# A change to a kernel

A Trainium2 kernel in Tile. Each change is traced through the code before it is run; then its result is given, and at the end why.

## The inputs

From the reference program:

~~~python
D_MODEL = 1024
BATCH = 1
SEQ = 256
DEPTH = 1
HEAD_DIM = 64
DIL_GROUPS = ((128, 1), (512, 4), (2048, 16))
A_HEADS_PER_GROUP = 4
A_HEADS = A_HEADS_PER_GROUP * len(DIL_GROUPS)
A_OUT = A_HEADS_PER_GROUP * HEAD_DIM
B_HEADS = 4
B_V_DIM = 2 * HEAD_DIM
B_OUT = B_HEADS * B_V_DIM
C_HEADS = 4
C_OUT = C_HEADS * HEAD_DIM
IDX_HEADS = 8
IDX_DIM = 64
TOPK_MAX = 256
D_FF = 2816
NUM_BUCKETS = 32
MAX_DISTANCE = 2048
BIAS_HEADS = A_HEADS + B_HEADS + C_HEADS
Q_BLOCK = 128
RMS_EPS = 1e-6
A_QKV_COLS = 3 * A_HEADS * HEAD_DIM
B_QK_COLS = 4 * B_HEADS * HEAD_DIM
B_V_COLS = B_HEADS * B_V_DIM
C_COLS = C_HEADS * HEAD_DIM + 2 * HEAD_DIM
IDX_COLS = IDX_HEADS * IDX_DIM + IDX_DIM + IDX_HEADS
GATE_COLS = 3 * D_MODEL
N_IN = A_QKV_COLS + B_QK_COLS + B_V_COLS + C_COLS + IDX_COLS + GATE_COLS
CTX_LEN = 256
GRID_W = 64
HY_WIDTH = 512
HY_BANDS = 16
HY_EMB = 2 * HY_BANDS + 1
HY_FILTER_ORDER = 64
HY_DECAY_TARGET = 1e-2
HY_DECAY_SHORT = 0.3
HY_DECAY_LONG = 1.5
def setup_inputs(seed=0):
    out = dict(first_inputs(seed))
    for name, value in second_inputs(seed + 1).items():
        if name != "x":
            out[name + "_2"] = value
    return out
def setup_inputs(seed=0):
    import zlib
    import numpy as np
    out = dict(_drawn_inputs(seed))
    spreads = {}
    factors = {'diff_lambda': 3.464,
     'hy_conv_b_2': 3.187,
     'hy_ffn_b1_2': 4.201,
     'hy_ffn_b2_2': 2.736,
     'hy_freq_2': 7.518,
     'rw_ln_b_2': 7.163}
    for name, (base, spread) in spreads.items():
        noise = np.random.default_rng([zlib.crc32(name.encode()), seed]).standard_normal(out[name].shape)
        drawn = base * np.exp(spread * noise) if base else spread * noise
        out[name] = jnp.asarray(drawn.astype(out[name].dtype))
    for name, factor in factors.items():
        out[name] = (out[name] * factor).astype(out[name].dtype)
    return out
~~~

## The kernel

This version passes the check below. Parts that the changes do not touch are left out, as marked.

~~~python
import math
from contextlib import ExitStack
import numpy as np
import concourse.bacc as bacc
import concourse.bass as bass
import concourse.tile as tile
from concourse import mybir
from concourse.bass_utils import run_bass_kernel_spmd as _run
F32 = mybir.dt.float32
F32R = mybir.dt.float32r
I32 = mybir.dt.int32
ALU = mybir.AluOpType
AF = mybir.ActivationFunctionType
AX = mybir.AxisListType
T = 256
D = 1024
KC = 8
DFF = 2816
# ... lines 19 to 23 left out
C_A, C_BQK, C_BV, C_C, C_IDX, C_GATE = 0, 2304, 3328, 3840, 4224, 4808
HYW = 512
RW0 = 1536
G2 = 3328
# ... lines 28 to 34 stand in the diff
               ("rk", 4), ("hyb", 4), ("n1pre", 8), ("qkg", 6), ("dnorm", 1), ("freq", 1), ("b1", 1),
               ("b2", 1)):
    PP_COLS[_n] = (_o, _o + _w)
    _o += _w
PP_W = _o
def _shape_constants():
    f32 = np.float32
    c = {}
    c["ident"] = np.eye(128, dtype=f32)
# ... lines 44 to 49 left out
    oh = np.zeros((32, 384), f32)
    for i in range(384):
        oh[bucket[max(dist[i], 0)], i] = 1.0
    c["onehot"] = oh
# ... lines 54 to 108 left out
    A = {}
# ... lines 110 to 112 left out
        A[name] = nc.dram_tensor(name, tuple(arr.shape), F32, kind="ExternalInput").ap()
# ... lines 114 to 141 left out
def _body(nc, tc, ctx, A, out):
    V, S, G, PE = nc.vector, nc.scalar, nc.gpsimd, nc.tensor
    PSUM = bass.MemoryType.PSUM
    keep = ctx.enter_context(tc.tile_pool(name="keep", bufs=1))
    small = ctx.enter_context(tc.tile_pool(name="small", bufs=4))
    dense = ctx.enter_context(ExitStack())
    hpool = dense.enter_context(tc.tile_pool(name="hpool", bufs=1))
    wraw = dense.enter_context(tc.tile_pool(name="wraw", bufs=4))
    wsp = dense.enter_context(tc.tile_pool(name="wsp", bufs=2))
    psM = ctx.enter_context(tc.tile_pool(name="psM", bufs=4, space=PSUM))
    psT = ctx.enter_context(tc.tile_pool(name="psT", bufs=2, space=PSUM))
    psX = ctx.enter_context(tc.tile_pool(name="psX", bufs=2, space=PSUM))
    dram = ctx.enter_context(tc.tile_pool(name="dram", bufs=1, space=bass.MemoryType.DRAM))
    def consts(name, shape, src=None, eng=None):
        t = keep.tile(list(shape), F32, name=name)
        (eng or S).dma_start(t, src if src is not None else A[name])
        return t
    xt = []
    for t in range(2):
        x_t = keep.tile([128, D], F32, name=f"x{t}")
        nc.sync.dma_start(x_t, A["x"][t * 128:(t + 1) * 128, :])
        xt.append(x_t)
    ident = consts("ident", [128, 128])
    pp = consts("pp", [128, PP_W])
    def P(name, i=0, n=1):
        a = PP_COLS[name][0]
        return pp[:, a + i:a + i + n]
    def bcast_row(pool, name, src, eng=None, **kw):
        n = src.shape[-1]
# ... lines 171 to 184 stand in the diff
            else:
                V.tensor_tensor(q, y, y, op=ALU.mult)
                V.tensor_tensor(q, q, h, op=ALU.mult)
            V.scalar_tensor_tensor(r if it == 2 else y, q, -1.5, y, op0=ALU.add, op1=ALU.mult)
        return r
    def mean_sq(x_ap, junk):
        ss = small.tile([128, 1], F32, name="ssq")
        n = x_ap.shape[-1]
        S.activation(junk, x_ap, AF.Square, scale=1.0 / math.sqrt(n), accum_out=ss)
        return ss
# ... lines 195 to 204 stand in the diff
    def wsplit(src, a, b):
        raw = wraw.tile([128, 1024], F32, name="wraw")
        rv = raw[:, :a * b].rearrange("p (a b) -> p a b", a=a)
        nc.sync.dma_start(rv, src.rearrange("(k p) n -> p k n", p=128))
        wh = wsp.tile([128, 1024], F32R, name="wh")[:, :a * b].rearrange("p (a b) -> p a b", a=a)
        wl = wsp.tile([128, 1024], F32R, name="wl")[:, :a * b].rearrange("p (a b) -> p a b", a=a)
        split(wh, wl, rv)
        return [(wh[:, j, :], wl[:, j, :]) for j in range(a)]
    def proj_tok(hT, w, kc, n0, n):
        hh, hl = hT
        ps = [psM.tile([128, 512], F32, name="mm")[:, :n] for _ in range(2)]
        for k0 in range(0, kc, 2):
            parts = wsplit(w[k0 * 128:(k0 + 2) * 128, n0:n0 + n], 2, n)
            for j, (wh, wl) in enumerate(parts):
                k = k0 + j
                for t in range(2):
                    sl = slice(t * 128, (t + 1) * 128)
                    PE.matmul(ps[t], hh[:, k, sl], wh, start=(k == 0), stop=False)
                    PE.matmul(ps[t], hh[:, k, sl], wl, start=False, stop=False)
                    PE.matmul(ps[t], hl[:, k, sl], wh, start=False, stop=(k == kc - 1))
        return ps
    def proj_feat_acc(o, parts, hT, k0, bank0):
        hh, hl = hT
        for j, (wh, wl) in enumerate(parts):
# ... lines 229 to 236 left out
    def proj_feat(hT, w, n0, n, take):
        mm = [psM.tile([128, 512], F32, name="mm") for _ in range((n + 255) // 256)]
# ... lines 239 to 248 left out
    def norm_T(xn, xs, gain_bc):
        hh, hl = new_hT()
        for t in range(2):
            rs = rsqrt(mean_sq(xs[t], xn[t]), 128, 1, 1e-6)
# ... lines 253 to 256 left out
    def ffn(xs, gain, wg, wu, wd, hooks):
        with ExitStack() as fx:
            tmp = fx.enter_context(tc.tile_pool(name="ffn_t", bufs=2))
            big = fx.enter_context(tc.tile_pool(name="ffn_b", bufs=1))
            gbc = bcast_row(tmp, "gbc", gain, bufs=1)
            nk = DFF // 128
            hid = big.tile([128, nk, T], F32, name="hid")
            hf = hid.rearrange("p a b -> p (a b)")
            hT = norm_T([hf[:, t * D:(t + 1) * D] for t in range(2)], xs, gbc)
            hooks.get(-1, lambda: None)()
            for n0 in range(0, DFF, 256):
                mm = [psM.tile([128, 512], F32, name="mm") for _ in range(2)]
# ... lines 269 to 274 left out
                S.activation(th, mm[0], AF.Tanh, scale=0.5)
                V.scalar_tensor_tensor(th, th, 1.0, mm[0], op0=ALU.add, op1=ALU.mult)
                V.tensor_tensor(hf[:, n0 * 2:n0 * 2 + 512], th, mm[1], op=ALU.mult)
                hooks.get(n0 // 256, lambda: None)()
            acc = [[psM.tile([128, 512], F32, name="mm") for _ in range(2)] for _ in range(2)]
            for k0 in range(0, nk, 2):
                fh = tmp.tile([128, 2, T], F32R, name="fh")
                fl = tmp.tile([128, 2, T], F32R, name="fl")
                split(fh, fl, hid[:, k0:k0 + 2, :])
                for j in range(2):
                    k = k0 + j
                    (wh, wl), = wsplit(wd[k * 128:(k + 1) * 128, :], 1, D)
                    for t in range(2):
                        sl = slice(t * 128, (t + 1) * 128)
                        for nh in range(2):
                            ns = slice(nh * 512, nh * 512 + 512)
                            PE.matmul(acc[t][nh], fh[:, j, sl], wh[:, ns], start=(k == 0), stop=False)
                            PE.matmul(acc[t][nh], fh[:, j, sl], wl[:, ns], start=False, stop=False)
                        for nh in range(2):
                            ns = slice(nh * 512, nh * 512 + 512)
                            PE.matmul(acc[t][nh], fl[:, j, sl], wh[:, ns], start=False, stop=(k == nk - 1))
            for t in range(2):
# ... lines 297 to 302 stand in the diff
            with tc.tile_pool(name="at_n", bufs=1) as nt:
# ... lines 304 to 325 stand in the diff
            dl = bcast_row(tmp, "dl", A["diff_lambda"].rearrange("a b -> (a b)"), bufs=1)
            dp = tmp.tile([128, 2, 64], F32, name="dp", bufs=1)
            dlv = dl.rearrange("p (a b c) -> p a b c", a=2, b=2)
            V.tensor_tensor(dp, dlv[:, :, 0, :], dlv[:, :, 1, :], op=ALU.mult)
# ... lines 330 to 335 left out
            gqk = tmp.tile([128, 3], F32, name="gqk", bufs=1)
            gv = P("qkg", 0, 6).rearrange("p (a b) -> p a b", b=2)
            V.scalar_tensor_tensor(gqk, gv[:, :, 0], 0.125, gv[:, :, 1], op0=ALU.mult, op1=ALU.mult)
            dump("hmixT", hT[0].bitcast(F32).rearrange("p a b -> p (a b)"))
# ... lines 340 to 348 stand in the diff
                return ap.unsqueeze(2).to_broadcast([ap.shape[0], ap.shape[1], n])
            def scaled(dst, ps, rs):
                V.tensor_tensor(v3(dst), v3(ps), bc(rs, 64), op=ALU.mult)
            tcount = [0]
            def evac_copy(dst, src):
                tcount[0] += 1
                if tcount[0] % 2:
# ... lines 356 to 395 stand in the diff
                S.activation(lg, lg, AF.Exp, bias=nm, accum_out=sm)
                ri = small.tile([128, 1], F32, name="ri")
                V.reciprocal(ri, sm)
# ... lines 399 to 410 stand in the diff
                nk = 128 * (t + 1)
                sl = slice(t * 128, (t + 1) * 128)
                acc = tmp.tile([128, 256], F32, name="isc")[:, :nk]
                for i in range(4):
                    hs = (i, i + 2) if i < 2 else (i + 2, i + 4)
                    r = slice((i % 2) * 64, (i % 2) * 64 + 64)
                    ps = psX.tile([128, 2, 256], F32, name="px")
                    for j, h in enumerate(hs):
                        PE.matmul(ps[:, j, :nk], qiT[r, h // 2, sl], kiT[r, :nk], start=True, stop=True)
                    rl = tmp.tile([128, 2, 256], F32, name="rl")
                    S.activation(rl[:, :, :nk], ps[:, :, :nk], AF.Relu, scale=0.125)
                    for j, h in enumerate(hs):
                        V.scalar_tensor_tensor(acc, rl[:, j, :nk], wi[:, t, h:h + 1],
                                               causal[:, 256 - nk:] if h == 0 else acc,
                                               op0=ALU.mult, op1=ALU.add)
                for r in range(8):
                    m8 = small.tile([128, 8], F32, name="m8")
                    V.max(m8, acc)
                    V.match_replace(acc, m8, acc, GONE)
                V.tensor_scalar(acc, acc, -2e38, NEG, op0=ALU.is_gt, op1=ALU.mult)
                for e in range(2):
                    ps = psX.tile([128, 2, 256], F32, name="px")
                    r = slice(e * 64, e * 64 + 64)
                    for pr in range(2):
                        PE.matmul(ps[:, pr, :nk], cqT[r, pr, sl], ckT[r, :nk], start=True, stop=True)
                    for pr in range(2):
                        h = 2 * pr + e
                        lg = tmp.tile([128, 768], F32, name="lgs")[:, :nk]
# ... lines 439 to 469 stand in the diff
                for h in range(4):
                    r = slice((h % 2) * 64, (h % 2) * 64 + 64)
                    ps = psX.tile([128, 2, 256], F32, name="px")
                    for m in range(2):
                        PE.matmul(ps[:, m, :nk], bqT[r, m * 2 + h // 2, sl], bkT[r, m * 2 + h // 2, :nk],
                                  start=True, stop=True)
                    ws = []
                    for m in range(2):
                        lg = tmp.tile([128, 768], F32, name="lgs")[:, :nk]
# ... lines 479 to 486 stand in the diff
                    V.scalar_tensor_tensor(l0, l1, r1, l0, op0=ALU.mult, op1=ALU.add)
                    po = psX.tile([128, 512], F32, name="px")[:, :128]
                    pv(l0, nk // 128, lambda j: bv[:, j, h * 128:h * 128 + 128], po)
# ... lines 490 to 550 stand in the diff
                for h in range(4):
                    lg = tmp.tile([128, 768], F32, name="lgs")[:, :3 * nk]
                    mx = small.tile([128, 3], F32, name="mx3")
                    for g in range(3):
                        hd = g * 4 + h
                        r = slice((hd % 2) * 64, (hd % 2) * 64 + 64)
                        ps = psX.tile([128, 512], F32, name="px")
                        PE.matmul(ps[:, :nk], aqT[r, hd // 2, sl], akT[r, hd // 2, :nk], start=True, stop=True)
                        V.tensor_tensor_reduce(lg[:, g * nk:(g + 1) * nk], ps[:, :nk], bias_of(t, hd, nk),
# ... lines 560 to 575 stand in the diff
                dump(f"oC{t}", oC[t])
            yT = new_hT()
            for t in range(2):
                sl = slice(t * 128, (t + 1) * 128)
                transposes(lambda j0, k, ps: split(yT[0][:, j0:j0 + k, sl], yT[1][:, j0:j0 + k, sl], ps), y[t], KC)
            for nh in range(2):
                ns = slice(nh * 512, nh * 512 + 512)
                po = proj_tok(yT, A["w_out"], KC, nh * 512, 512)
                for t in range(2):
                    V.scalar_tensor_tensor(xs[t][:, ns], po[t], 0.5, xs[t][:, ns], op0=ALU.mult, op1=ALU.add)
    mfm = keep.tile([128, 2, 2, KC], F32, name="mfm")
    mrows = dram.tile([12, 512], F32, name="mrows")
    def modulation(side, blocks):
        with ExitStack() as fx:
            tmp = fx.enter_context(tc.tile_pool(name="md_t", bufs=1, side=side))
# ... lines 591 to 593 left out
            S.activation(th, cr, AF.Tanh, scale=0.5)
            V.tensor_scalar(th, th, 0.5, 0.5, op0=ALU.mult, op1=ALU.add)
            V.tensor_tensor(cr, cr, th, op=ALU.mult)
            pt = psT.tile([128, 4, 128], F32, name="tr")
            PE.transpose(pt[:, 0, :16], cr, ident[:16, :16])
# ... lines 599 to 603 left out
            for b in blocks:
# ... lines 605 to 608 left out
                ps = psX.tile([128, 512], F32, name="px")
# ... lines 610 to 622 left out
                pt = psT.tile([128, 4, 128], F32, name="tr")
# ... lines 624 to 635 left out
    def norm_mod_T(tmp, xs, r, hT=None, tag="nm_u"):
        hh, hl = hT or new_hT()
        for t in range(2):
            xn = tmp.tile([128, D], F32, name="xn")
            rs = rsqrt(mean_sq(xs[t], xn), 128, 1, 1e-6)
            V.tensor_scalar(xn, xs[t], rs, None, op0=ALU.mult)
            sl = slice(t * 128, (t + 1) * 128)
            def put(j0, k, ps):
                u = tmp.tile([128, 4, 128], F32, name="nm_u", tag=tag)
                for j in range(k):
                    c = j0 + j
                    V.tensor_scalar(u[:, j, :], ps[:, j, :], mfm[:, r, 0, c:c + 1], mfm[:, r, 1, c:c + 1],
                                    op0=ALU.mult, op1=ALU.add)
                split(hh[:, j0:j0 + k, sl], hl[:, j0:j0 + k, sl], u)
# ... lines 650 to 676 left out
    def mix_take(c, z, j):
        def take(ci, ps):
            zz, jj = z(ci), j + ci
            V.tensor_scalar(zz, ps, c["mu01"][:, jj:jj + 1], None, op0=ALU.mult)
            V.scalar_tensor_tensor(zz[:, 1:T], ps[:, 0:T - 1], P("mu", jj), zz[:, 1:T], op0=ALU.mult, op1=ALU.add)
            V.scalar_tensor_tensor(zz[:, 0:T - 1], ps[:, 1:T], P("mu", 14 + jj), zz[:, 0:T - 1],
                                   op0=ALU.mult, op1=ALU.add)
        return take
    def rwkv(rp, c, zr, zk, zv, zl, S0):
# ... lines 686 to 695 left out
            ps = psT.tile([128, 4, 128], F32, name="tr")
# ... lines 697 to 705 left out
        ssp = psX.tile([128, 512], F32, name="px")
# ... lines 707 to 710 left out
        rs = rsqrt(ssp[:, 0:16], 128, 16, 1e-24, op=ALU.max)
        rst_ = psT.tile([128, 4, 128], F32, name="tr")
# ... lines 713 to 718 left out
        for p2 in range(2):
            ps = psX.tile([128, 2, T], F32, name="px")
# ... lines 721 to 729 left out
        AR, TB, W = {}, {}, {}
# ... lines 731 to 733 left out
        psY = [psM.tile([128, 512], F32, name="mm") for _ in range(2)] if emit else None
# ... lines 735 to 743 left out
                ps = psX.tile([128, 4, HT], F32, name="px")
# ... lines 745 to 750 left out
                ps = psX.tile([128, 4, HT], F32, name="px")
# ... lines 752 to 804 left out
                        ps = psX.tile([128, 512], F32, name="px")[:, :4 * w].rearrange("p (q w) -> p q w", w=w)
# ... lines 806 to 823 left out
                ps = psT.tile([128, 512], F32, name="tr")
# ... lines 825 to 835 left out
                    ps = psT.tile([128, 4, 128], F32, name="tr")
# ... lines 837 to 843 left out
        mx = rp.tile([128, 32, 32], F32, name="mx", tag="sq")
# ... lines 845 to 877 left out
        ps = psX.tile([128, 16, 32], F32, name="px")
# ... lines 879 to 887 left out
        ps = psX.tile([128, 16, 32], F32, name="px")
# ... lines 889 to 921 left out
                pu = psT.tile([128, 512], F32, name="tr")
# ... lines 923 to 932 left out
            pz = psT.tile([128, 512], F32, name="tr")
# ... lines 934 to 942 left out
                ps = psX.tile([128, 4, 128], F32, name="px")
# ... lines 944 to 962 left out
        G.tensor_tensor(kms, kms, zr, op=ALU.mult)
# ... lines 964 to 966 left out
    def context_states(side):
        with ExitStack() as fx:
            tmp = fx.enter_context(tc.tile_pool(name="cx_t", bufs=1, side=side))
            c = rw_consts(tmp)
            zk = tmp.tile([128, 4, T], F32, name="zk")
            zv = tmp.tile([128, 4, T], F32, name="zv")
            zl = tmp.tile([128, T], F32, name="zl")
            with tc.tile_pool(name="cx_p", bufs=1, side=side) as t2:
                cx = [t2.tile([128, D], F32, name=f"ctx{t}") for t in range(2)]
                for t in range(2):
                    S.dma_start(cx[t], A["ctx_2"][t * 128:(t + 1) * 128, :])
                hT = norm_mod_T(t2, cx, 1, [t2.tile([128, KC, T], F32R, name=nm) for nm in ("chh", "chl")])
                w = A["w_in_2"]
                proj_feat(hT, w, RW0 + 512, 512, mix_take(c, lambda i: zk[:, i, :], 4))
                proj_feat(hT, w, RW0 + 1024, 512, mix_take(c, lambda i: zv[:, i, :], 8))
                proj_feat(hT, w, RW0 + 1536, 128, mix_take(c, lambda i: zl, 12))
            rp = fx.enter_context(tc.tile_pool(name="cx", bufs=1, side=side))
            S_, _, _, _ = rwkv(rp, c, None, zk, zv, zl, None)
            for d in range(2):
                dump(f"Sctx{d}", S_[d].rearrange("p a b c -> p (a b c)"))
                S.dma_start(Sctx[d], S_[d].rearrange("p a b c -> p (a b c)"))
    def load_kc(pool, name, src, kc, eng=None):
# ... lines 989 to 1007 left out
                ps = psX.tile([128, 512], F32, name="px")
# ... lines 1009 to 1035 left out
                p0 = psX.tile([128, 512], F32, name="px")
                PE.matmul(p0, h2[:, sl], w3[:, 0:512], start=True, stop=True)
                p1 = psX.tile([128, 512], F32, name="px")
# ... lines 1039 to 1047 left out
            psn = psX.tile([128, 512], F32, name="px")
# ... lines 1049 to 1053 left out
                ps = psX.tile([128, 512], F32, name="px")
# ... lines 1055 to 1060 left out
            ps = psX.tile([128, 512], F32, name="px")
# ... lines 1062 to 1069 left out
            def take(ci, ps):
                z, j = u[i][:, ci, :], i * 4 + ci
                S.activation(z, ps, AF.Identity, scale=P("convw", 12 + j), bias=P("convb", j))
                V.scalar_tensor_tensor(z[:, 1:T], ps[:, 0:T - 1], P("convw", j), z[:, 1:T],
                                       op0=ALU.mult, op1=ALU.add)
                V.scalar_tensor_tensor(z[:, 0:T - 1], ps[:, 1:T], P("convw", 24 + j), z[:, 0:T - 1],
                                       op0=ALU.mult, op1=ALU.add)
# ... lines 1077 to 1080 left out
        G.tensor_tensor(z, u[2], u[1], op=ALU.mult)
        zt = tmp.tile([128, 2, HYW], F32, name="zt", tag="u1")
        for t in range(2):
            ps = psM.tile([128, 512], F32, name="mm")
# ... lines 1085 to 1090 left out
            zf = [psM.tile([128, 512], F32, name="mm") for _ in range(2)]
# ... lines 1092 to 1104 left out
        for p2 in range(2):
            ps = psM.tile([128, 2, T], F32, name="mm")
# ... lines 1107 to 1121 left out
        for nh in range(2):
# ... lines 1123 to 1125 left out
    def mixer2(xs, spec, dft, spx):
# ... lines 1127 to 1131 left out
        with ExitStack() as fx:
            with ExitStack() as f2:
# ... lines 1134 to 1150 left out
                rp = f2.enter_context(tc.tile_pool(name="rw", bufs=1))
# ... lines 1152 to 1180 left out
                bon = psX.tile([128, 512], F32, name="px")
# ... lines 1182 to 1190 left out
                    pg = psX.tile([128, 512], F32, name="px")
# ... lines 1192 to 1242 left out
    def moe(xs):
        with ExitStack() as fx:
# ... lines 1245 to 1250 left out
            with ExitStack() as f2:
# ... lines 1252 to 1269 left out
                for t in range(2):
                    sl = slice(t * 128, (t + 1) * 128)
                    rs = rsqrt(mean_sq(xs[t], h2[t]), 128, 1, 1e-6)
# ... lines 1273 to 1276 left out
                    ps = psX.tile([128, 512], F32, name="px")
                    for k in range(KC):
                        PE.matmul(ps[:, :NE], h2T[:, k, sl], rw[:, k, :], start=(k == 0), stop=(k == KC - 1))
                    mx = small.tile([128, 1], F32, name="mx")
# ... lines 1281 to 1286 left out
                    pt = psT.tile([128, 4, 128], F32, name="tr")
# ... lines 1288 to 1298 left out
                on = t1.tile([NE, T], F32, name="on")
# ... lines 1300 to 1303 left out
                pt = psT.tile([128, 4, 128], F32, name="tr")
# ... lines 1305 to 1313 left out
                    ps = psX.tile([128, 512], F32, name="px")
# ... lines 1315 to 1321 left out
                for t in range(2):
                    V.tensor_tensor(ph[:, t], ph[:, t], aff[:, t, :].unsqueeze(2).to_broadcast([128, NE, CAP]), op=ALU.mult)
                    for e0 in range(0, NE, 4):
                        pt = psT.tile([128, 4, 128], F32, name="tr")
# ... lines 1326 to 1331 left out
            acc = [[psM.tile([128, 512], F32, name="mm") for _ in range(2)] for _ in range(2)]
# ... lines 1333 to 1337 left out
            for e in range(NE):
# ... lines 1339 to 1341 left out
                    ps = psX.tile([128, 512], F32, name="px")
# ... lines 1343 to 1352 left out
                pt = psT.tile([128, 4, 128], F32, name="tr")
# ... lines 1354 to 1360 left out
                for nh in range(2):
                    ns = slice(nh * 512, nh * 512 + 512)
                    ps = psT.tile([128, 512], F32, name="tr")
                    for q in range(4):
                        for g in range(4):
                            PE.matmul(ps[32 * g:32 * g + 32, :], hid[:, q, 32 * g:32 * g + 32],
                                      w2t[q][g // 2][:, g % 2, ns], start=(q == 0), stop=(q == 3),
                                      skip_group_check=True)
                    S.activation(ye[:, nh, :], ps, AF.Copy)
# ... lines 1370 to 1373 left out
            for t in range(2):
                mo = tmp.tile([128, D], F32, name="mo", bufs=1)
                for nh in range(2):
                    S.activation(mo[:, nh * 512:nh * 512 + 512], acc[t][nh], AF.Copy)
                dump(f"moe{t}", mo)
                jk = tmp.tile([128, D], F32, name="jk", bufs=1)
                rs = rsqrt(mean_sq(mo, jk), 128, 1, 1e-6)
                V.scalar_tensor_tensor(mo, mo, rs, m5p, op0=ALU.mult, op1=ALU.mult)
# ... lines 1382 to 1388 stand in the diff
    attention(xt)
    mark("attn")
    for t in range(2):
        dump(f"x2{t}", xt[t])
    spx = ExitStack()
    spec = []
    def filter_and_modulation():
        sp = spx.enter_context(tc.tile_pool(name="sp", bufs=1, side="right"))
        spec.append(sp.tile([128, 2, 2, HYW], F32, name="spec"))
        spec.append(load_kc(sp, "dft", A["dft"], 2))
        hyena_filter(spec[0], spec[1], "right")
        modulation("right", (1, 2))
# ... lines 1401 to 1405 left out
    dense.close()
# ... lines 1407 to 1418 left out
~~~

## The check

Each version is built for the chip and then run in the instruction-level simulator with its race detector on. The run must end, and the outputs must be finite and agree with the reference within bounds. A version can fail by a data race, a semaphore race, a deadlock, NaN or inf, wrong values, a read of memory that it has not written, or a refusal by the build. The simulator fills memory that was never written with NaN and refuses most reads of bytes that still belong to an earlier tile. Tile gives a tile its slot at its first write; tiles of one tag take their slots in the order in which the code first writes them, while other ready work may be reordered; a deadlock over slots is found when the kernel is built. The race detector takes semaphore waits and drains, with what follows from them, as order. Queue order serves between TensorE's matmuls and transposes, except in the row-tile case below; on another engine it does not order a compute instruction's write after an earlier compute instruction's read, whatever the distance. It also counts as data races, when nothing orders them, two engines on one PSUM bank and 32-partition quadrant, reads included; two matmuls from different row tiles of one tiling mode into one bank and quadrant; and two Pool instructions in which different Q7 cores both read or both write the same 16 partitions, the cores being counted from each operand's start partition. A wait on an engine's compute instruction covers its earlier compute instructions. Most reads of SBUF or PSUM bytes last written under another tensor's name are refused, padding included.

## Change 1, to the kernel above

~~~diff
--- before.py
+++ after.py
@@ -28,7 +28,7 @@
 DEC = math.exp(-0.5)
 CH = 64
 NCH = T // CH
-HOOK1 = 3
+HOOK1 = 2
 PP_COLS = {}
 _o = 0
 for _n, _w in (("convw", 36), ("convb", 12), ("mu", 28), ("w0", 8), ("a0", 8), ("kk", 4), ("ka", 4),
@@ -171,14 +171,14 @@
         t = pool.tile([128, n], F32, name=name, **kw)
         (eng or S).dma_start(t, src.rearrange("(o n) -> o n", o=1).to_broadcast([128, n]))
         return t
-    def rsqrt(ss, p, n, eps, op=ALU.add):
-        h = small.tile([128, n], F32, name="rsz")[:p]
+    def rsqrt(ss, p, n, eps, op=ALU.add, pool=None):
+        h = (pool or small).tile([128, n], F32, name="rsz")[:p]
         V.tensor_scalar(h, ss, float(eps), 0.5, op0=op, op1=ALU.mult)
-        yi = small.tile([128, n], I32, name="rsi")[:p]
+        yi = (pool or small).tile([128, n], I32, name="rsi")[:p]
         V.tensor_scalar(yi, h.bitcast(I32), -0.5, 1597463007.0 - 2.0 ** 22 - 2.0 ** 31, op0=ALU.mult, op1=ALU.add)
         y = yi.bitcast(F32)
-        q = small.tile([128, n], F32, name="rsq")[:p]
-        r = small.tile([128, n], F32, name="rsr")[:p]
+        q = (pool or small).tile([128, n], F32, name="rsq")[:p]
+        r = (pool or small).tile([128, n], F32, name="rsr")[:p]
         for it in range(3):
             if n == 1:
                 V.tensor_scalar(q, y, y, h, op0=ALU.mult, op1=ALU.mult)
@@ -195,10 +195,10 @@
     def split(dst_h, dst_l, src):
         S.activation(dst_h, src, AF.Copy)
         V.tensor_tensor(dst_l, src, dst_h.bitcast(F32), op=ALU.subtract)
-    def transposes(dst_fn, src, n):
+    def transposes(dst_fn, src, n, dense=True):
         for j0 in range(0, n, 4):
             k = min(4, n - j0)
-            ps = psT.tile([128, 4, 128], F32, name="tr")
+            ps = psM.tile([128, 4, 128], F32, name="mm") if dense else psT.tile([128, 4, 128], F32, name="tr")
             for j in range(k):
                 PE.transpose(ps[:, j, :], src[:, (j0 + j) * 128:(j0 + j + 1) * 128], ident)
             dst_fn(j0, k, ps[:, :k, :])
@@ -297,6 +297,21 @@
                 for nh in range(2):
                     ns = slice(nh * 512, nh * 512 + 512)
                     V.scalar_tensor_tensor(xs[t][:, ns], acc[t][nh], 0.25, xs[t][:, ns], op0=ALU.mult, op1=ALU.add)
+    skew = dram.tile([20, 128, 384], F32, name="skew")
+    def bias_rows():
+        with tc.tile_pool(name="br", bufs=1, side="right") as tmp:
+            onehot = tmp.tile([32, 384], F32, name="onehot")
+            S.dma_start(onehot, A["onehot"])
+            bmask = tmp.tile([20, 384], F32, name="bmask")
+            S.dma_start(bmask, A["biasmask"])
+            table = tmp.tile([32, 20], F32, name="table")
+            S.dma_start(table, A["rel_bias"])
+            pb = psX.tile([128, 512], F32, name="px")
+            PE.matmul(pb[:20, :384], table, onehot, start=True, stop=True)
+            V.tensor_tensor(bmask, pb[:20, :384], bmask, op=ALU.add)
+            bd = dram.tile([20, 384], F32, name="bd")
+            G.dma_start(bd, bmask)
+            G.dma_start(skew, bd[:].unsqueeze(1).to_broadcast([20, 128, 384]))
     def attention(xs):
         with ExitStack() as fx:
             tmp = fx.enter_context(tc.tile_pool(name="at_t", bufs=2))
@@ -304,22 +319,10 @@
                 hT = norm_T([nt.tile([128, D], F32, name=f"xn{t}") for t in range(2)], xs,
                             bcast_row(nt, "gbc", A["mix_norm"]))
             big = fx.enter_context(tc.tile_pool(name="at_b", bufs=1))
+            small2 = fx.enter_context(tc.tile_pool(name="small2", bufs=2))
             w_in = A["w_in"]
-            onehot = tmp.tile([32, 384], F32, name="onehot", bufs=1)
-            S.dma_start(onehot, A["onehot"])
-            bmask = tmp.tile([20, 384], F32, name="bmask", bufs=1)
-            S.dma_start(bmask, A["biasmask"])
-            table = tmp.tile([32, 20], F32, name="table", bufs=1)
-            S.dma_start(table, A["rel_bias"])
             causal = tmp.tile([128, 256], F32, name="causal", bufs=1)
             S.dma_start(causal, A["causal"])
-            pb = psX.tile([128, 512], F32, name="px")
-            PE.matmul(pb[:20, :384], table, onehot, start=True, stop=True)
-            V.tensor_tensor(bmask, pb[:20, :384], bmask, op=ALU.add)
-            bd = dram.tile([20, 384], F32, name="bd")
-            G.dma_start(bd, bmask)
-            skew = dram.tile([20, 128, 384], F32, name="skew")
-            G.dma_start(skew, bd[:].unsqueeze(1).to_broadcast([20, 128, 384]))
             bias = big.tile([128, 20, 256], F32, name="bias")
             sk = skew[:]
             G.dma_start(bias, bass.AP(sk.tensor, sk.offset + 127, [[383, 128], [128 * 384, 20], [1, 256]]))
@@ -340,9 +343,9 @@
             def head_rs(ps, nh):
                 sq = tmp.tile([128, 512], F32, name="sq", bufs=1)
                 S.activation(sq[:, :nh * 64], ps, AF.Square, scale=0.125)
-                ss = small.tile([128, 8], F32, name="hss")[:, :nh]
+                ss = small2.tile([128, 8], F32, name="hss")[:, :nh]
                 V.tensor_reduce(ss, sq[:, :nh * 64].rearrange("p (h e) -> p h e", e=64), axis=AX.X, op=ALU.add)
-                return rsqrt(ss, 128, nh, 1e-6)
+                return rsqrt(ss, 128, nh, 1e-6, pool=small2)
             def v3(ap):
                 return ap.rearrange("p (h e) -> p h e", e=64)
             def bc(ap, n):
@@ -356,40 +359,75 @@
                     S.activation(dst, src, AF.Copy)
                 else:
                     V.tensor_copy(dst, src)
-            p1 = proj_tok(hT, w_in, KC, C_C, 512)
-            p2 = proj_tok(hT, w_in, KC, C_C + 512, 456)
+            oA = [big.tile([128, 256], F32, name=f"oA{t}") for t in range(2)]
+            oB = [big.tile([128, 512], F32, name=f"oB{t}") for t in range(2)]
+            oC = [big.tile([128, 256], F32, name=f"oC{t}") for t in range(2)]
+            def evac_later(jobs):
+                last = None
+                for n0, n, take in jobs:
+                    ps = proj_tok(hT, w_in, KC, n0, n)
+                    if last:
+                        last()
+                    last = lambda take=take, ps=ps: take(ps)
+                return last
             cqT = big.tile([128, 2, T], F32, name="cqT")
             ckT = big.tile([128, T], F32, name="ckT")
             cv = big.tile([128, 2, 64], F32, name="cv")
             qiT = big.tile([128, 4, T], F32, name="qiT")
             kiT = big.tile([128, T], F32, name="kiT")
             wi = big.tile([128, 2, 8], F32, name="wi")
-            for t in range(2):
-                sl = slice(t * 128, (t + 1) * 128)
-                rs = head_rs(p1[t][:, :320], 5)
-                qn = tmp.tile([128, 512], F32, name="qn")
-                scaled(qn[:, :256], p1[t][:, :256], rs[:, :4])
-                kn = tmp.tile([128, 2, 64], F32, name="kn", bufs=1)
-                V.tensor_scalar(kn[:, 0, :], p1[t][:, 256:320], rs[:, 4:5], None, op0=ALU.mult)
-                V.tensor_scalar(kn[:, 1, :], p1[t][:, 256:320], rs[:, 4:5], None, op0=ALU.mult)
-                S.activation(cv[:, t, :], p1[t][:, 320:384], AF.Copy)
-                qi = tmp.tile([128, 512], F32, name="qi", bufs=1)
-                S.activation(qi[:, 0:128], p1[t][:, 384:512], AF.Copy)
-                S.activation(qi[:, 128:512], p2[t][:, :384], AF.Copy)
-                ki = tmp.tile([128, 2, 64], F32, name="ki", bufs=1)
-                V.tensor_copy(ki[:, 0, :], p2[t][:, 384:448])
-                V.tensor_copy(ki[:, 1, :], p2[t][:, 384:448])
-                V.tensor_scalar(wi[:, t, :], p2[t][:, 448:456], 8 ** -0.5, None, op0=ALU.mult)
-                ps = psT.tile([128, 4, 128], F32, name="tr")
-                PE.transpose(ps[:, 0, :], qn[:, 0:128], ident)
-                PE.transpose(ps[:, 1, :], qn[:, 128:256], ident)
-                PE.transpose(ps[:, 2, :], kn.rearrange("p a b -> p (a b)"), ident)
-                PE.transpose(ps[:, 3, :], ki.rearrange("p a b -> p (a b)"), ident)
-                S.activation(cqT[:, :, sl], ps[:, 0:2, :], AF.Copy)
-                V.tensor_scalar(ckT[:, sl], ps[:, 2, :], gqk[:, 2:3], None, op0=ALU.mult)
-                V.tensor_copy(kiT[:, sl], ps[:, 3, :])
-                transposes(lambda j0, k, ps: S.activation(qiT[:, :, sl], ps, AF.Copy), qi, 4)
-            def softmax_pv(lg, nk, mx, vf, ps_o, os):
+            bqT = big.tile([128, 4, T], F32, name="bqT")
+            bkT = big.tile([128, 4, T], F32, name="bkT")
+            bv = big.tile([128, 2, 512], F32, name="bv")
+            aqT = big.tile([128, 6, T], F32, name="aqT")
+            akT = big.tile([128, 6, T], F32, name="akT")
+            av = big.tile([128, 2, 768], F32, name="av")
+            def take_c(p1, p2):
+                for t in range(2):
+                    sl = slice(t * 128, (t + 1) * 128)
+                    rs = head_rs(p1[t][:, :320], 5)
+                    qn = tmp.tile([128, 512], F32, name="qn")
+                    scaled(qn[:, :256], p1[t][:, :256], rs[:, :4])
+                    for j in range(2):
+                        V.tensor_scalar(qn[:, 256 + j * 64:320 + j * 64], p1[t][:, 256:320], rs[:, 4:5], None,
+                                        op0=ALU.mult)
+                        V.tensor_copy(qn[:, 384 + j * 64:448 + j * 64], p2[t][:, 384:448])
+                    S.activation(cv[:, t, :], p1[t][:, 320:384], AF.Copy)
+                    qi = tmp.tile([128, 512], F32, name="qi", bufs=1)
+                    S.activation(qi[:, 0:128], p1[t][:, 384:512], AF.Copy)
+                    S.activation(qi[:, 128:512], p2[t][:, :384], AF.Copy)
+                    V.tensor_scalar(wi[:, t, :], p2[t][:, 448:456], 8 ** -0.5, None, op0=ALU.mult)
+                    def put(j0, k, ps):
+                        S.activation(cqT[:, :, sl], ps[:, 0:2, :], AF.Copy)
+                        V.tensor_scalar(ckT[:, sl], ps[:, 2, :], gqk[:, 2:3], None, op0=ALU.mult)
+                        V.tensor_copy(kiT[:, sl], ps[:, 3, :])
+                    transposes(put, qn, 4)
+                    transposes(lambda j0, k, ps: S.activation(qiT[:, :, sl], ps, AF.Copy), qi, 4)
+            def take_qk(ps, put):
+                for t in range(2):
+                    rs = head_rs(ps[t], 8)
+                    qn = tmp.tile([128, 512], F32, name="qn")
+                    scaled(qn, ps[t], rs)
+                    transposes(lambda j0, k, pt: put(slice(t * 128, (t + 1) * 128), pt), qn, 4)
+            def put_bq(sl, pt):
+                S.activation(bqT[:, :, sl], pt, AF.Copy)
+            def put_bk(sl, pt):
+                V.tensor_scalar(bkT[:, :, sl], pt, gqk[:, 1:2], None, op0=ALU.mult)
+            def put_a(b):
+                def put(sl, pt):
+                    nq = max(0, min(4, 6 - b))
+                    if nq:
+                        S.activation(aqT[:, b:b + nq, sl], pt[:, :nq, :], AF.Copy)
+                    if nq < 4:
+                        V.tensor_scalar(akT[:, b + nq - 6:b - 2, sl], pt[:, nq:, :], gqk[:, 0:1], None, op0=ALU.mult)
+                return put
+            def take_v(dst, c0):
+                def take(ps):
+                    for t in range(2):
+                        n = ps[t].shape[-1]
+                        S.activation(dst[:, t, c0:c0 + n], ps[t], AF.Copy)
+                return take
+            def softmax(lg, mx):
                 nm = small.tile([128, 1], F32, name="nm")
                 V.tensor_scalar(nm, mx, -1.0, None, op0=ALU.mult)
                 sm = small.tile([128, 1], F32, name="sm")
@@ -399,12 +437,9 @@
                 return ri
             def pv(lg, nk, vf, ps_o):
                 pT = tmp.tile([128, 6, 128], F32, name="pT")
-                transposes(lambda j0, k, ps: evac_copy(pT[:, j0:j0 + k, :], ps), lg, nk)
+                transposes(lambda j0, k, ps: evac_copy(pT[:, j0:j0 + k, :], ps), lg, nk, dense=False)
                 for j in range(nk):
                     PE.matmul(ps_o, pT[:, j, :], vf(j), start=(j == 0), stop=(j == nk - 1))
-            oA = [big.tile([128, 256], F32, name=f"oA{t}") for t in range(2)]
-            oB = [big.tile([128, 512], F32, name=f"oB{t}") for t in range(2)]
-            oC = [big.tile([128, 256], F32, name=f"oC{t}") for t in range(2)]
             def bias_of(t, h, nk):
                 return bias[:, h, 0:256] if t else bias[:, h, 128:256]
             def attn_c(t):
@@ -439,31 +474,10 @@
                         V.tensor_tensor(lg, ps[:, pr, :nk], bias_of(t, 16 + h, nk), op=ALU.add)
                         mx = small.tile([128, 1], F32, name="mx")
                         V.tensor_tensor_reduce(lg, lg, acc, 1.0, GONE, ALU.add, ALU.max, accum_out=mx)
-                        ri = softmax_pv(lg, nk // 128, mx, None, None, None)
+                        ri = softmax(lg, mx)
                         po = psX.tile([128, 512], F32, name="px")[:, :64]
                         pv(lg, nk // 128, lambda j: cv[:, j, :], po)
                         V.tensor_scalar(oC[t][:, h * 64:h * 64 + 64], po, ri, None, op0=ALU.mult)
-            pq = proj_tok(hT, w_in, KC, C_BQK, 512)
-            pk = proj_tok(hT, w_in, KC, C_BQK + 512, 512)
-            bqT = big.tile([128, 4, T], F32, name="bqT")
-            bkT = big.tile([128, 4, T], F32, name="bkT")
-            bv = big.tile([128, 2, 512], F32, name="bv")
-            for t in range(2):
-                sl = slice(t * 128, (t + 1) * 128)
-                for pz, dst in ((pq, bqT), (pk, bkT)):
-                    rs = head_rs(pz[t], 8)
-                    qn = tmp.tile([128, 512], F32, name="qn")
-                    scaled(qn, pz[t], rs)
-                    if dst is bqT:
-                        transposes(lambda j0, k, ps: S.activation(dst[:, :, sl], ps, AF.Copy), qn, 4)
-                    else:
-                        transposes(lambda j0, k, ps: V.tensor_scalar(
-                            dst[:, :, sl], ps, gqk[:, 1:2], None, op0=ALU.mult), qn, 4)
-            pvv = proj_tok(hT, w_in, KC, C_BV, 512)
-            for t in range(2):
-                S.activation(bv[:, t, :], pvv[t], AF.Copy)
-            for t in range(2):
-                attn_c(t)
             def attn_b(t):
                 nk = 128 * (t + 1)
                 sl = slice(t * 128, (t + 1) * 128)
@@ -479,8 +493,7 @@
                         mx = small.tile([128, 1], F32, name="mx")
                         V.tensor_tensor_reduce(lg, ps[:, m, :nk], bias_of(t, 12 + h, nk), 1.0, GONE,
                                                ALU.add, ALU.max, accum_out=mx)
-                        ri = softmax_pv(lg, nk // 128, mx, None, None, None)
-                        ws.append((lg, ri))
+                        ws.append((lg, softmax(lg, mx)))
                     (l0, r0), (l1, r1) = ws
                     V.tensor_tensor(r1, r1, nlam, op=ALU.mult)
                     V.tensor_scalar(l0, l0, r0, None, op0=ALU.mult)
@@ -490,61 +503,6 @@
                     jk = tmp.tile([128, 128], F32, name="jk")
                     rs = rsqrt(mean_sq(po, jk), 128, 1, 1e-6)
                     V.tensor_scalar(oB[t][:, h * 128:h * 128 + 128], po, rs, 0.8, op0=ALU.mult, op1=ALU.mult)
-            aqT = big.tile([128, 6, T], F32, name="aqT")
-            akT = big.tile([128, 6, T], F32, name="akT")
-            av = big.tile([128, 2, 768], F32, name="av")
-            for c0 in range(0, 2304, 512):
-                n = min(512, 2304 - c0)
-                pa = proj_tok(hT, w_in, KC, c0, n)
-                for t in range(2):
-                    sl = slice(t * 128, (t + 1) * 128)
-                    if c0 < 1536:
-                        rs = head_rs(pa[t], 8)
-                        qn = tmp.tile([128, 512], F32, name="qn")
-                        scaled(qn, pa[t], rs)
-                        def put(j0, k, ps):
-                            b = c0 // 128
-                            nq = max(0, min(4, 6 - b))
-                            if nq:
-                                S.activation(aqT[:, b:b + nq, sl], ps[:, :nq, :], AF.Copy)
-                            if nq < 4:
-                                V.tensor_scalar(akT[:, b + nq - 6:b - 2, sl], ps[:, nq:, :], gqk[:, 0:1],
-                                                None, op0=ALU.mult)
-                        transposes(put, qn, 4)
-                    else:
-                        S.activation(av[:, t, c0 - 1536:c0 - 1536 + n], pa[t], AF.Copy)
-            for t in range(2):
-                attn_b(t)
-            y = [big.tile([128, D], F32, name=f"y{t}") for t in range(2)]
-            ydone = []
-            def branch(i, w, kc, src, tags, scale=None):
-                oh = big.tile([128, kc, T], F32R, name="oh", tag=tags[0])
-                ol = big.tile([128, kc, T], F32R, name="ol", tag=tags[1])
-                for t in range(2):
-                    sl = slice(t * 128, (t + 1) * 128)
-                    def put(j0, k, ps):
-                        if scale is not None:
-                            ob = tmp.tile([128, 4, 128], F32, name="qn")
-                            V.tensor_scalar(ob, ps, scale, None, op0=ALU.mult)
-                            ps = ob
-                        split(oh[:, :, sl], ol[:, :, sl], ps)
-                    transposes(put, src[t], kc)
-                for nh in range(2):
-                    ns = slice(nh * 512, nh * 512 + 512)
-                    pg = proj_tok(hT, w_in, KC, C_GATE + i * D + nh * 512, 512)
-                    gs = []
-                    for t in range(2):
-                        g_ = tmp.tile([128, 512], F32, name="gt")
-                        S.activation(g_, pg[t], AF.Tanh, scale=0.5)
-                        gs.append(g_)
-                    pb = proj_tok((oh, ol), A[w], kc, nh * 512, 512)
-                    for t in range(2):
-                        if not ydone:
-                            V.scalar_tensor_tensor(y[t][:, ns], gs[t], 1.0, pb[t], op0=ALU.add, op1=ALU.mult)
-                        else:
-                            V.scalar_tensor_tensor(gs[t], gs[t], 1.0, pb[t], op0=ALU.add, op1=ALU.mult)
-                            G.tensor_tensor(y[t][:, ns], y[t][:, ns], gs[t], op=ALU.add)
-                ydone.append(i)
             def attn_a(t):
                 nk = 128 * (t + 1)
                 sl = slice(t * 128, (t + 1) * 128)
@@ -560,16 +518,74 @@
                                                1.0, GONE, ALU.add, ALU.max, accum_out=mx[:, g:g + 1])
                     m1 = small.tile([128, 1], F32, name="mx")
                     V.tensor_reduce(m1, mx, axis=AX.X, op=ALU.max)
-                    ri = softmax_pv(lg, 3 * nk // 128, m1, None, None, None)
+                    ri = softmax(lg, m1)
                     po = psX.tile([128, 512], F32, name="px")[:, :64]
                     kt = nk // 128
                     pv(lg, 3 * kt, lambda j: av[:, j % kt, ((j // kt) * 4 + h) * 64:((j // kt) * 4 + h) * 64 + 64], po)
                     V.tensor_scalar(oA[t][:, h * 64:h * 64 + 64], po, ri, None, op0=ALU.mult)
-            branch(2, "w_branch_c", 2, oC, ("cqT", "oCl"))
+            y = [big.tile([128, D], F32, name=f"y{t}") for t in range(2)]
+            ydone = []
+            def gates(i, nh):
+                pg = proj_tok(hT, w_in, KC, C_GATE + i * D + nh * 512, 512)
+                gs = []
+                for t in range(2):
+                    g_ = tmp.tile([128, 512], F32, name="gt", bufs=4)
+                    S.activation(g_, pg[t], AF.Tanh, scale=0.5)
+                    gs.append(g_)
+                return gs
+            def branch_in(kc, src, tags, scale=None):
+                oh = big.tile([128, kc, T], F32R, name="oh", tag=tags[0])
+                ol = big.tile([128, kc, T], F32R, name="ol", tag=tags[1])
+                for t in range(2):
+                    sl = slice(t * 128, (t + 1) * 128)
+                    def put(j0, k, ps):
+                        if scale is not None:
+                            ob = tmp.tile([128, 4, 128], F32, name="qn")
+                            V.tensor_scalar(ob, ps, scale, None, op0=ALU.mult)
+                            ps = ob
+                        split(oh[:, :, sl], ol[:, :, sl], ps)
+                    transposes(put, src[t], kc)
+                return oh, ol
+            def branch(w, kc, oT, nh, gs):
+                ns = slice(nh * 512, nh * 512 + 512)
+                pb = proj_tok(oT, A[w], kc, nh * 512, 512)
+                for t in range(2):
+                    if nh not in ydone:
+                        V.scalar_tensor_tensor(y[t][:, ns], gs[t], 1.0, pb[t], op0=ALU.add, op1=ALU.mult)
+                    else:
+                        V.scalar_tensor_tensor(gs[t], gs[t], 1.0, pb[t], op0=ALU.add, op1=ALU.mult)
+                        G.tensor_tensor(y[t][:, ns], y[t][:, ns], gs[t], op=ALU.add)
+                ydone.append(nh)
+            p1 = proj_tok(hT, w_in, KC, C_C, 512)
+            p2 = proj_tok(hT, w_in, KC, C_C + 512, 456)
+            def first(ps):
+                take_c(p1, p2)
+                for t in range(2):
+                    attn_c(t)
+                take_qk(ps, put_a(0))
+            last = evac_later([(0, 512, first)] +
+                              [(c0, 512, lambda ps, c0=c0: take_qk(ps, put_a(c0 // 128))) for c0 in (512, 1024)] +
+                              [(1536, 512, take_v(av, 0)), (2048, 256, take_v(av, 512))])
+            p3 = proj_tok(hT, w_in, KC, C_BQK, 512)
+            last()
             for t in range(2):
                 attn_a(t)
-            branch(1, "w_branch_b", 4, oB, ("bqT", "bkT"), P("dnorm"))
-            branch(0, "w_branch_a", 2, oA, ("qiT", "oCl"))
+            last = evac_later([(C_BQK + 512, 512, lambda ps: (take_qk(p3, put_bq), take_qk(ps, put_bk))),
+                               (C_BV, 512, take_v(bv, 0))])
+            last()
+            for t in range(2):
+                attn_b(t)
+            cT = branch_in(2, oC, ("cqT", "oCl"))
+            for nh in range(2):
+                branch("w_branch_c", 2, cT, nh, gates(2, nh))
+            gs = [gates(0, nh) for nh in range(2)]
+            aT = branch_in(2, oA, ("qiT", "oCl"))
+            for nh in range(2):
+                branch("w_branch_a", 2, aT, nh, gs[nh])
+            gs = [gates(1, nh) for nh in range(2)]
+            bT = branch_in(4, oB, ("bqT", "bkT"), P("dnorm"))
+            for nh in range(2):
+                branch("w_branch_b", 4, bT, nh, gs[nh])
             for t in range(2):
                 dump(f"oA{t}", oA[t])
                 dump(f"oB{t}", oB[t])
@@ -1382,7 +1398,7 @@
                 V.tensor_tensor(mo, mo, xs[t], op=ALU.add)
                 nc.sync.dma_start(out[t * 128:(t + 1) * 128, :], mo)
     ffn(xt, A["ffn1_norm"], A["ffn1_w_gate"], A["ffn1_w_up"], A["ffn1_w_down"],
-        {-1: lambda: modulation("right", (0,)), HOOK1: lambda: context_states("right")})
+        {-1: lambda: (modulation("right", (0,)), bias_rows()), HOOK1: lambda: context_states("right")})
     for t in range(2):
         dump(f"x1{t}", xt[t])
     mark("ffn1")
~~~

### Trace

1. The diff in order.
 - `HOOK1 = 2`: `context_states` is emitted after FFN slice 2 instead of slice 3.
 - `rsqrt(..., pool=None)`: `rsz`, `rsi`, `rsq` and `rsr` may come from another pool.
 - `transposes(..., dense=True)`: the PSUM tile is now `psM` tag `mm` (4 slots) unless `dense=False`, which keeps `psT` tag `tr` (2 slots).
 - `skew` and `bias_rows`: bias preparation moves into the FFN hook, in a right-side pool `br`.
 - `attention`: `small2` (bufs=2) is added, and the onehot/bmask/table block is removed.
 - `head_rs`: uses `small2`.
 - The C projection block becomes `take_c`, `take_qk`, `put_*`, `take_v` and `evac_later`; `kn` and `ki` fold into `qn[:, 256:512]`.
 - `softmax_pv` becomes `softmax`; `pv` passes `dense=False`.
 - The B and A blocks move; `branch` splits into `gates`, `branch_in` and `branch`; `gt` gets bufs=4.
 - A new driver sequence is added, and the ffn1 hook -1 runs `modulation` and then `bias_rows`.

2. HOOK1. Does `context_states` still follow its inputs? Hook -1 runs `modulation("right", (0,))` before any slice, and `norm_mod_T` reads `mfm`. Slice 2 is still after hook -1, so `modulation` stays ahead of it in the code. The lines that fill `mfm` are left out, but their relative order is unchanged.

3. `bias_rows`. Its matmul writes `pb[:20, :384]`, which is 1536 bytes and fits one bank. V adds into `bmask`, G stores `bd`, and G then broadcasts `bd` into `skew`. `skew` is created before `attention` and written under that name before `G.dma_start(bias, ...)` reads it. The last element read within one head is 127 + 383·127 + 255 = 49023, below 128·384 = 49152. The dependencies through the DRAM tiles are those of the old block, and `br` holds only about 3 KiB. Nothing fails here.

4. `rsqrt` and `head_rs` with bufs=2. `take_c` at t=0 and t=1 takes two `rsr` slots, and the next `head_rs` needs the first back. `rs` is last read by the `tensor_scalar` into `qn`, so release of the first depends on `qn` being writable. At t=0 and t=1 `qn` has two free slots, so the first two uses pass.

5. SBUF space. Added: two more 2048-byte `gt` slots, 4096 bytes, plus `small2` of 5 tags × 2 × 32 = 320. Removed: `onehot` 1536, `bmask` 1536, `table` 96 padded, `kn` 512, `ki` 512 and `hss` in `small` 4 × 32 = 128, together 4320. The net is +96 bytes. The total cannot be formed from the printed lines.

6. `take_c` operands. `qn[:, 256:384]` receives two copies of K and `qn[:, 384:512]` two copies of ki, 64 columns each. All 512 columns are written before the four transposes. `ps[:, 2, :]` is then the duplicated K and `ps[:, 3, :]` the duplicated ki, as before. Each transpose tile is 2 KiB, one bank. Values agree.

7. Slots of `mm` in the driver. The order in which the code writes `mm` tiles is traced here. `p1 = proj_tok(...)` writes tiles 1 and 2, and `p2 = proj_tok(...)` writes tiles 3 and 4. All four slots of `psM` are taken.
 In `evac_later`, trip 0 runs `ps = proj_tok(hT, w_in, KC, 0, 512)`, tiles 5 and 6 (call them j0). `if last:` is false, and `last` becomes the lambda that calls `first`. Trip 1 runs `proj_tok` at column 512, tiles 7 and 8 (j1). Only then does `last()` run `first`, whose first line is `take_c(p1, p2)`. Tile 9 is the transpose of `qn` for t=0, tile 10 that of `qi` for t=0.
 Question: can tiles 5 to 8 get slots when the readers of tiles 1 to 4 are traced later?

8. What may run early. Other ready work may be reordered, so the reads in `take_c` may be scheduled ahead of j0. For t=0, `head_rs`, `scaled`, the `qn` pieces, `cv`, both `qi` pieces and `wi` read `p1[0]` and `p2[0]` without needing an `mm` slot. Both tiles are then released. Tiles 5 and 6, j0[0] and j0[1], take those two slots. The suspicion in its simplest form closes: holding four tiles is not enough to block j0.

9. Tile 7, j1[0]. The four slots are now `p1[1]`, `p2[1]`, j0[0] and j0[1]. One must be released.
 - `p1[1]`: among its readers is `S.activation(qi[:, 0:128], p1[t][:, 384:512], AF.Copy)` at t=1.
 - `p2[1]`: among its readers is `S.activation(qi[:, 128:512], p2[t][:, :384], AF.Copy)` at t=1.
 Both write the second `qi`, and that tile is `tmp.tile([128, 512], F32, name="qi", bufs=1)`. Its one slot is held by the t=0 `qi` until `transposes(lambda ..., qi, 4)` has read it. That call is dense by default, so its output is `mm` tile 10.
 Tiles of one tag are first written in code order, so tile 10 cannot be written before tiles 7, 8 and 9. Hence neither `p1[1]` nor `p2[1]` can be released before tile 7 is placed.

10. j0 as a way out. Its reader is `take_qk(ps, put_a(0))` at the end of `first`. `scaled(qn, ps[t], rs)` there writes the third `qn`. `qn` has the pool's bufs=2, held by the t=0 and t=1 tiles of `take_c`. The t=0 `qn` is released only after its transposes, `mm` tile 9, again behind tiles 7 and 8. So j0[0] is not released, and j0[1] is read later still.

11. The cycle closes. Tile 7 needs a slot from one of `p1[1]`, `p2[1]`, j0[0] and j0[1]. Each waits on a transpose into tile 9 or 10, and those follow tile 7 in the tag's order. No reordering of other work breaks it, since every edge is a slot, the tag's first-write order or a data dependency. The old code put these transposes in `psT` and had p1 and p2 evacuated before the next `proj_tok`, so neither edge existed there.

12. Remaining places. In the later `evac_later` steps four tiles are alive and the older pair is read before its transposes: `ps[0]` frees after `scaled`, giving the transpose a slot. Before B, p3 takes two slots while the last `take_v` holds two, and `last()` frees those. The second call repeats the shape: p3 (2), ps (2), then the C_BV projection needs two more before `take_qk(p3, put_bq)`. Here `qn` has two slots, so both p3 tiles can be read without a new `mm` tile, and C_BV can proceed. In the branches, `gs` holds four `gt` slots at most, matching bufs=4. Only the first sequence blocks.

13. Weighing. The bias move, the values and the indices hold. The deciding fault is the `mm` ordering at j1, where eight projection tiles precede the first transpose in a four-slot tag, and `qi` and `qn` tie their release to that transpose. It holds on every schedule, and a slot deadlock is found when the kernel is built, ahead of any race or value check. The forecast is a deadlock.

Verdict before the run: it deadlocks (chance of passing: 5 in 100).

### Result

The version deadlocked.

~~~text
DeadlockException: Deadlock detected!
Tile qi_4081 (needed by I-4082, InstActivation from kernel.py::397) is waiting for a slot of tag 'qi' (without tag= or offset=, a tile's tag is its name) of pool 'at_t' (bufs=1); all of that tag's slots are held by qi_4037.
Tile mm_3937 (needed by I-3945, InstMatmult from kernel.py::222) is waiting for a slot of tag 'mm' (without tag= or offset=, a tile's tag is its name) of pool 'psM' (bufs=4); all of that tag's slots are held by mm_3716, mm_3790, mm_3863, mm_3864.
Tile wh_3977 (needed by I-3979, InstActivation from kernel.py::196) is waiting for a slot of tag 'wh' (without tag= or offset=, a tile's tag is its name) of pool 'wsp' (bufs=2); all of that tag's slots are held by wh_3941, wh_3959.
Tile wraw_4455 (needed by I-4456, InstDMACopy from kernel.py::208) is waiting for a slot of tag 'wraw' (without tag= or offset=, a tile's tag is its name) of pool 'wraw' (bufs=4); all of that tag's slots are held by wraw_3975, wraw_3993, wraw_4419, wraw_4437.
Tile qn_4382 (needed by I-4383, InstTensorTensor from kernel.py::354) is waiting for a slot of tag 'qn' (without tag= or offset=, a tile's tag is its name) of pool 'at_t' (bufs=2); all of that tag's slots are held by qn_4030, qn_4074.
If the tiles on a line above must be live at the same time, raise bufs= for their tag or give some of them another tag.
  line 138, in kernel: with tile.TileContext(nc, schedule_with_timeline_sim=True) as tc, ExitStack() as ctx:
~~~

## Trying a fix

Steps 9 to 11 found it: mm_3937 is tile 7; qi_4081 waits on qi_4037 and qn_4382 on qn_4030 and qn_4074, all behind dense transposes. Both `take_c` transposes must leave `mm`; moving only one leaves `qi` or `qn` blocked. `psT` keeps the overlapped projections.

~~~diff
--- before.py
+++ after.py
@@ -402,6 +402,6 @@
                         V.tensor_scalar(ckT[:, sl], ps[:, 2, :], gqk[:, 2:3], None, op0=ALU.mult)
                         V.tensor_copy(kiT[:, sl], ps[:, 3, :])
-                    transposes(put, qn, 4)
-                    transposes(lambda j0, k, ps: S.activation(qiT[:, :, sl], ps, AF.Copy), qi, 4)
+                    transposes(put, qn, 4, dense=False)
+                    transposes(lambda j0, k, ps: S.activation(qiT[:, :, sl], ps, AF.Copy), qi, 4, dense=False)
             def take_qk(ps, put):
                 for t in range(2):
~~~

With the transposes in `tr`, `qi` and both `qn` slots come free without an `mm` tile, so `p1[1]` and `p2[1]` are released for j1, and j0 is read before its own transposes. No SBUF or PSUM is added. At C_BV four projection tiles are alive before the p3 transposes, but `take_v(bv, 0)` can free two early. Left-out callers of the dense default remain the risk. Chance of passing: 83 in 100.

The patched version passed the check.

The run confirms that both moves together cure the deadlock for the check; neither ran alone, and the patched version was not run on a chip. "Both `take_c` transposes must leave `mm`" is too strong: calling `take_c(p1, p2)` before `evac_later` would, by the printed order, also break the cycle. Given up is the dense output of these four calls; `tr` has two slots, shared with `attn_c`. The pass shows no further place to mend.

## Why change 1 failed

The deciding rule is in the check: tiles of one tag are first written in code order, so no reordering of other ready work lets a transpose take an `mm` slot ahead of a projection traced before it. Before the change two things protected these lines: the transposes that are now in `take_c` wrote `psT`, and both projection pairs were evacuated in the code before the next `proj_tok`.

On a chip. The build stops while the instructions are being ordered, so no program exists and nothing reaches a chip.

The trace in hindsight. Steps 7 to 11 decided it and hold against the message. The sums recount: 49023 below 49152, and 4416 bytes added less 4320 removed gives 96.

Step 12's "C_BV can proceed" holds; the transposes that follow need one thing more. With the `p3`, `C_BQK + 512` and `C_BV` projections traced first, they need at least one `C_BV` tile evacuated early by `take_v`, which needs no new `mm` slot. The patched version keeps that sequence, and its pass bears the step's conclusion out.

Step 2 rested partly on left-out `mfm` lines, and step 5 formed no total. The patched version's pass gives no sign of a fault in either.

To carry over. When tiles of different uses share a tag, such as projections and transposes, and the reads that free them are traced later, list that tag's tiles in first-write order. At each full point, check that some holder can be released without a tile of the tag still to come, counting the `bufs` of each tile its readers write.
